# Two-layer transformer trunk: self-attention, memory cross-attention, gated feed-forward, RMS norms

A Trainium2 kernel in Tile, and a series of changes to it. Each change is traced through the code, then its result is given.

`Trunk.run` calls `emit` twice: a planning pass with a `Null` engine object records the order of weight loads, and a second pass emits the instructions. Matrix operands are kept as a float32r high part and a low part, and `feat` sums three matmuls per k-tile into a PSUM bank. Each layer drives a dense generator beside an attention generator through `drive`, which advances a cost clock and runs delayed callbacks. `norm_block` normalizes a block of `h` and transposes it into `uh` and `ul`; `finish` normalizes a projection and adds it to `h`. Semaphores come from the framework's tracking of tile accesses, and tiles that share a tag with one buffer take the slot in turn.

## The inputs

The reference program's inputs, by name, type and shape:

~~~text
x: float32 [1, 512, 1024]
mem: float32 [1, 256, 1024]
positions: int32 [1, 512]
mix_pre_g: float32 [2, 1024]
mix_post_g: float32 [2, 1024]
mem_pre_g: float32 [2, 1024]
mem_kv_g: float32 [2, 1024]
mem_post_g: float32 [2, 1024]
ffn_pre_g: float32 [2, 1024]
ffn_post_g: float32 [2, 1024]
a_w_in: float32 [1, 1024, 3072]
a_w_out: float32 [1, 1024, 1024]
b_w_in: float32 [1, 1024, 3072]
b_w_out: float32 [1, 1024, 1024]
b_lam_q1: float32 [1, 64]
b_lam_k1: float32 [1, 64]
b_lam_q2: float32 [1, 64]
b_lam_k2: float32 [1, 64]
b_sub_g: float32 [1, 128]
c_w_in: float32 [0, 1024, 1280]
c_w_out: float32 [0, 1024, 1024]
c_sink: float32 [0, 16]
x_wq: float32 [2, 1024, 1024]
x_wkv: float32 [2, 1024, 2048]
x_wo: float32 [2, 1024, 1024]
w_gate_up: float32 [2, 1024, 5632]
w_down: float32 [2, 2816, 1024]
~~~

## The kernel

This version passes the check below. Parts that the changes do not touch are left out, as marked.

~~~python
import math
import numpy as np
import concourse.bass as bass
from concourse import mybir
F32 = mybir.dt.float32
F32R = mybir.dt.float32r
BF16 = mybir.dt.bfloat16
I32 = mybir.dt.int32
AF = mybir.ActivationFunctionType
ALU = mybir.AluOpType
AX = mybir.AxisListType
P = 128
S = 512
D = 1024
NB = S // P
DK = D // P
FT = 22
NP = 3
NS = FT - NP
NMEM = 256
EPS = 1e-6
NEG = -1e30
LAM_INIT = 0.8 - 0.6 * math.exp(-0.3)
TWO_PI = 2.0 * math.pi
def _chop(v, bits):
    m, e = math.frexp(v)
    s = 1 << bits
    return math.floor(m * s) / s * 2.0 ** e
# ... lines 29 to 31 left out
MAGIC = 1.5 * 2.0 ** 23
class Null:
    def __getattr__(self, name):
        return Null()
    def __call__(self, *a, **k):
        return Null()
    def __getitem__(self, i):
        return Null()
class Trunk:
    def __init__(self, tc, t, stack):
        self.tc = tc
        self.t = t
        pool = stack.enter_context(tc.tile_pool(name="sb", bufs=1))
        psum = stack.enter_context(
            tc.tile_pool(name="ps", bufs=1, space=bass.MemoryType.PSUM)
        )
        def sb(name, shape, dt=F32):
            return pool.tile(shape, dt, name=name)
# ... lines 50 to 53 left out
        self.R = [pool.tile([P, 2, S], F32R, name=f"r{i}", tag=f"r{i}") for i in range(22)]
# ... lines 55 to 62 left out
        self.pages = [
            pool.tile([P, 7 * S], dt, name=f"page{i}", tag=f"page{i}") for i, dt in ((0, F32), (1, F32R))
# ... lines 65 to 70 left out
        self.bank = [psum.tile([P, S], F32, name=f"bank{i}") for i in range(8)]
    def run(self):
        self.plan = []
        self.nc, self.planning = Null(), True
        self.emit()
        self.nc, self.planning = self.tc.nc, False
        self.emit()
    def page(self, i, name, dt=F32):
        if not self.planning:
            self.pages[i] = self.pool.tile([P, 7 * S], dt, name=name, tag=f"page{i}")
        return self.pages[i]
    def page0(self):
        x = self.pages[0]
        self.raw = [x[:, :D], x[:, D : 2 * D]]
        self.mask = x[:, 2 * D : 2 * D + 896]
        self.junk = x[:, 2 * D + 896 : 2 * D + 896 + S].bitcast(BF16)
    def page1(self):
        x = self.pages[1]
        self.qz = [x[:, i * D : (i + 1) * D].rearrange("p (a b) -> p a b", a=2) for i in range(2)]
        for z in self.qz:
            self.nc.gpsimd.memset(z[64:128, 0].bitcast(F32), 0.0)
            self.nc.gpsimd.memset(z[0:64, 1].bitcast(F32), 0.0)
    def reset(self):
        self.issued = self.loaded = self.taken = self.nring = 0
# ... lines 95 to 105 left out
    def pick(self, what, items):
        i = self.rot.get(what, 0)
        self.rot[what] = i + 1
        return items[i % len(items)]
    def stat(self, n):
        if self.nsmall + n > 160:
            self.nsmall = 0
        a = self.small[:, self.nsmall : self.nsmall + n]
        self.nsmall += n
        return a
    def accbank(self):
        return self.pick("acc", self.accs)
    def sbank(self):
        return self.pick("s", self.sbanks)
    def tbank(self):
        return self.pick("t", self.tbanks)
    def pin(self, on):
        if self.planning:
            return
        if on and self.pinned is None:
            self.pinned = self.tc.manual_schedule(engines={mybir.EngineType.PE})
            self.pinned.__enter__()
        if not on and self.pinned is not None:
            self.pinned.__exit__(None, None, None)
            self.pinned = None
    def later(self, delay, fn):
        self.due.append((self.clock + delay, len(self.due), fn))
    def tick(self, cost):
        self.clock += cost
        while self.due and min(self.due)[0] <= self.clock:
            d = min(self.due)
            self.due.remove(d)
            d[2]()
    def flush(self):
        while self.due:
            d = min(self.due)
            self.due.remove(d)
            d[2]()
    def drive(self, dense, att=None, rate=1.0):
        streams = [dense, att] if att is not None else [dense]
        need = [None] * len(streams)
        done = [0.0] * len(streams)
        live = [True] * len(streams)
        base = [None]
        stuck = 0
        def free(i):
            return live[i] and (need[i] is None or need[i]())
        def step(i):
            try:
                if i == 1 and self.PRIO and not self.planning:
                    with self.tc.high_priority(offset=self.PRIO):
                        x = next(streams[i])
                else:
                    x = next(streams[i])
            except StopIteration:
                live[i] = False
                return
            if callable(x):
                need[i] = x
                return
            need[i] = None
            if i == 1 and base[0] is None:
                base[0] = done[0]
            done[i] += x
            self.tick(x)
        while any(live):
            if len(streams) == 2 and free(1):
                if not free(0) or base[0] is None or done[1] <= (done[0] - base[0]) * rate:
                    step(1)
                    continue
            if free(0):
                step(0)
            elif len(streams) == 2 and live[1] and need[1] is not None and not live[0]:
                need[1] = None
            else:
                stuck += 1
                assert stuck < 100, "stuck"
                self.tick(0.5)
    def split(self, src, hi, lo):
        self.nc.scalar.activation(hi, src, AF.Copy)
        self.nc.vector.tensor_sub(lo, src, hi.bitcast(F32))
    def buffers(self, name):
        if isinstance(name, int):
            return self.wh[name], self.wl[name]
        return [self.R[i].rearrange("p a b -> p (a b)") for i in name]
    def plain(self, i):
        return Null() if self.planning else self.pool.tile([P, D], F32, name=f"m{i}", tag=f"r{i}")
    def restore(self, i):
        if not self.planning:
            self.R[i] = self.pool.tile([P, 2, S], F32R, name=f"r{i}", tag=f"r{i}")
    def staging(self, i):
        return self.extra[i - 2] if i in (2, 3, 4) else self.raw[i % 2]
    def limit(self):
        return len(self.plan) if self.hold is None else self.hold
    def fetch(self, upto):
        while not self.planning and self.loaded < min(upto, self.limit()):
            self.nc.sync.dma_start(self.staging(self.loaded), self.plan[self.loaded][0])
            self.loaded += 1
    def issue(self):
        while not self.planning and self.issued < self.limit():
            i = self.issued
            self.fetch(i + 1)
            src, eng, buf, gate = self.plan[i]
            if buf in self.busy or (gate is not None and not gate()):
                return
            self.busy.add(buf)
            self.issued += 1
            raw = self.staging(i)
            hi, lo = self.buffers(buf)
            if i < 3:
                eng = self.START[i]
            self.nc.scalar.activation(hi, raw, AF.Copy)
            (self.nc.gpsimd if eng else self.nc.vector).tensor_tensor(
                lo, raw, hi.bitcast(F32), ALU.subtract
            )
    def weight(self, src, spare=None, gate=None, eng=0):
        i = self.taken
        self.taken += 1
        if self.planning:
            if spare is None:
                spare = self.nring % 3
                self.nring += 1
            self.plan.append((src, eng, spare, gate))
        self.issue()
        assert self.planning or i < self.issued
        return (*self.buffers(self.plan[i][2]), i)
    def used(self, i):
        self.busy.discard(self.plan[i][2])
        self.issue()
    def gain(self, slot, row):
        self.nc.sync.dma_start(self.g[slot], row.to_broadcast([P, D]))
        return self.g[slot]
    def square(self, src):
        ss = self.stat(1)
        self.nc.scalar.activation(
            self.junk[:, : src.shape[-1]], src, AF.Square, accum_out=ss
        )
        return ss
    def mean(self, ss, add=EPS):
        m = self.stat(1)
        self.nc.gpsimd.tensor_scalar(m, ss, 1.0 / D, add, ALU.mult, ALU.add)
        return m
    def rsqrt(self, m):
        q = self.stat(1)
        self.nc.gpsimd.tensor_tensor(q, m, self.half, ALU.pow)
        return q
    def transposes(self, u, hi, lo):
        nc = self.nc
        tb = self.tbank()
        for k in range(4):
            nc.tensor.transpose(
                tb[:, k * P : (k + 1) * P], u[:, k * P : (k + 1) * P], self.ident
            )
        tv = tb.rearrange("p (k t) -> p k t", k=4)
        nc.scalar.activation(hi, tv, AF.Copy)
        nc.vector.tensor_sub(lo, tv, hi.bitcast(F32))
    def norm_block(self, b, g, delay):
        h = self.h[b]
        ts = slice(b * P, (b + 1) * P)
        r = self.rsqrt(self.mean(self.square(h)))
        for j in range(2):
            js = slice(j * S, (j + 1) * S)
            u = self.pick("un", self.f[5:9])
            self.nc.vector.scalar_tensor_tensor(u, h[:, js], r, g[:, js], ALU.mult, ALU.mult)
            ks = slice(4 * j, 4 * j + 4)
            self.later(
                delay + 0.7 * j,
                lambda u=u, ks=ks: self.transposes(u, self.uh[:, ks, ts], self.ul[:, ks, ts]),
            )
    def feat(self, out, wh, wl, xh, xl, cols):
        nc = self.nc
        wh = wh.rearrange("p (k n) -> p k n", k=DK)
        wl = wl.rearrange("p (k n) -> p k n", k=DK)
        cost = 0.65 if cols.stop - cols.start == S else 0.33
        for k in range(DK):
            nc.tensor.matmul(out, wh[:, k], xh(k)[:, cols], start=k == 0, stop=False)
            nc.tensor.matmul(out, wh[:, k], xl(k)[:, cols], start=False, stop=False)
            nc.tensor.matmul(out, wl[:, k], xh(k)[:, cols], start=False, stop=k == DK - 1)
            yield cost
    def u_h(self, k):
        return self.uh[:, k]
    def u_l(self, k):
        return self.ul[:, k]
    def feats(self, items, halves=0, eng=0, guards=None):
        full = slice(0, S)
        if halves:
            ws = [self.weight(src, eng=eng) for src, _ in items[:halves]]
            banks = self.bank[0:halves]
            self.rot["acc"] = 0
            for c in (slice(0, 256), slice(256, 512)):
                if c.start:
                    self.flush()
                for (src, evac), w, bank in zip(items, ws, banks):
                    yield from self.feat(bank[:, c], *w[:2], self.u_h, self.u_l, c)
                    if c.start:
                        self.used(w[2])
                        evac(bank)
            self.pin(False)
        for n, (src, evac) in enumerate(items[halves:]):
# ... lines 305 to 311 left out
    def close(self, w, ktiles, act, ready, gpost, gnext, spares, between=None, ahead=None):
# ... lines 313 to 365 left out
        for b in range(NB):
            m0[b] = self.mean(self.square(banks[b]))
            nc.vector.tensor_mul(yg[b], banks[b], gpost()[:, :S])
        self.tbanks = self.bank[6:8]
        banks = [self.bank[i] for i in (3, 0, 4, 5)]
        last = []
        for c in range(nchunk):
# ... lines 373 to 376 left out
                self.mark["n1", c] = self.clock
                self.used(wt[2])
                continue
            if c == nchunk - tail:
                self.pin(True)
            last.append((c, self.weight(w[1, c], *spares[1 + c - nchunk + tail])))
        for b in range(NB):
            for c, wt in last:
                yield from mm(b, c, wt, banks[b])
            if b == NB - 1:
                for c, wt in last:
                    self.used(wt[2])
            self.finish(b, banks[b], yg[b], m0[b], gpost(), gnext)
    def finish(self, b, bank, y0, m0, gpost, gnext):
        nc = self.nc
        y1 = self.f[4]
        ss = self.square(bank)
        nc.vector.tensor_mul(y1, bank, gpost[:, S:])
        r = self.rsqrt(self.mean(ss, m0))
        h = self.h[b]
        for j, y in enumerate((y0, y1)):
            js = slice(j * S, (j + 1) * S)
            nc.vector.scalar_tensor_tensor(h[:, js], y, r, h[:, js], ALU.mult, ALU.add)
            if gnext is None:
                nc.sync.dma_start(self.t["out"][b * P : (b + 1) * P, js], h[:, js])
        if gnext is not None:
            self.norm_block(b, gnext(), 5.5)
    def setup(self):
        nc, t = self.nc, self.t
        def x(b):
            nc.sync.dma_start(self.h[b], t["x"][b * P : (b + 1) * P, :])
        self.extra = [self.plain(i) for i in (4, 5, 6)]
        nc.vector.memset(self.half, -0.5)
        self.page0()
        self.page1()
        x(0)
        g = None
        for w in self.FIRST:
            if w == "g":
                g = self.gain(0, t["mix_pre_g"][0:1])
            elif w == "i":
                nc.sync.dma_start(self.ident, t["ident"])
            elif w in "123":
                x(int(w))
            else:
                self.fetch(self.loaded + 1)
        for w in "01w23":
            if w == "w":
                self.issue()
                continue
            b = int(w)
            self.norm_block(b, g, 0.0 if b < 2 else 1.5 * b)
            if b < 2:
                self.flush()
    DIRECT = (7,)
    START = (1, 0, 1)
    FIRST = "i1gww23www"
    def rope_tables(self):
        nc, t = self.nc, self.t
        n = 4 * 8
        pos = self.f[0][:, 0:4].bitcast(I32)
        nc.sync.dma_start(pos, t["positions"])
        inv = self.f[0][:, 8:16]
        nc.sync.dma_start(inv, t["inv"].to_broadcast([P, 8]))
        g = nc.vector
        posf = self.f[0][:, 16:20]
        g.tensor_copy(posf, pos)
        def tl(i):
            return self.f[1][:, i * n : (i + 1) * n]
        ang, kk, khi, klo, r, a, sn, cs = [tl(i) for i in range(8)]
        for b in range(4):
            g.tensor_scalar(ang[:, b * 8 : b * 8 + 8], inv, posf[:, b : b + 1], None, ALU.mult)
        g.tensor_scalar(kk, ang, 1.0 / TWO_PI, None, ALU.mult)
        g.tensor_scalar(kk, kk, MAGIC, None, ALU.add)
        g.tensor_scalar(kk, kk, MAGIC, None, ALU.subtract)
        g.tensor_scalar(khi, kk, 1.0 / 4096, None, ALU.mult)
        g.tensor_scalar(khi, khi, MAGIC, None, ALU.add)
        g.tensor_scalar(khi, khi, MAGIC, None, ALU.subtract)
        g.tensor_scalar(khi, khi, 4096.0, None, ALU.mult)
        g.tensor_tensor(klo, kk, khi, ALU.subtract)
        src = ang
        for c in (C1, C2, C3):
            for q in (khi, klo):
                g.tensor_scalar(a, q, c, None, ALU.mult)
                g.tensor_tensor(r, src, a, ALU.subtract)
                src = r
        lim = 3.1415925
        g.tensor_scalar(r, r, lim, -lim, ALU.min, ALU.max)
        nc.scalar.activation(sn, r, AF.Sin)
        g.tensor_scalar(a, r, -1.0, None, ALU.mult)
        g.tensor_tensor(a, a, r, ALU.max)
        g.tensor_scalar(a, a, -1.0, 0.5 * math.pi, ALU.mult, ALU.add)
        nc.scalar.activation(cs, a, AF.Sin)
        ex = [self.f[i].rearrange("p (b c) -> p b c", b=4) for i in (2, 3)]
        g.memset(ex[0], 1.0)
        g.memset(ex[1], 0.0)
        csv = cs.rearrange("p (b c) -> p b c", b=4)
        snv = sn.rearrange("p (b c) -> p b c", b=4)
        for e in (0, 64):
            for o in (0, 8):
                g.tensor_copy(ex[0][:, :, e + o : e + o + 8], csv)
            g.tensor_scalar(ex[1][:, :, e : e + 8], snv, -1.0, None, ALU.mult)
            g.tensor_copy(ex[1][:, :, e + 8 : e + 16], snv)
        def expand():
            for x, dst in zip(ex, (self.rc, self.rs)):
                tb = self.tbank()
                for b in range(4):
                    nc.tensor.transpose(tb[:, b * P : (b + 1) * P], x[:, b], self.ident)
                nc.vector.tensor_copy(dst, tb)
        self.later(6.0, expand)
    def lambdas(self):
        nc, t = self.nc, self.t
        v = self.f[4][:, 0:256]
        nc.sync.dma_start(v, t["lam"].to_broadcast([P, 256]))
        nc.sync.dma_start(self.gsub, t["sub_g"])
        pr = self.f[4][:, 256:384]
        v4 = v.rearrange("p (a b c) -> p a b c", a=2, b=2)
# ... lines 494 to 496 left out
        s = self.stat(2)
        nc.vector.tensor_reduce(s, pr.rearrange("p (a c) -> p a c", a=2), AX.X, ALU.add)
        e = self.stat(2)
        nc.scalar.activation(e, s, AF.Exp)
        d = self.stat(1)
        nc.vector.tensor_sub(d, e[:, 1:2], e[:, 0:1])
        nc.vector.tensor_scalar(self.lam, d, LAM_INIT, None, ALU.subtract)
        nc.vector.tensor_scalar(self.gsub, self.gsub, 1.0 - LAM_INIT, None, ALU.mult)
    SWAP = [(i ^ 8) if i < 16 else i for i in range(32)]
    def rope(self, bank):
        nc = self.nc
        x, xs = self.pick("rope", [(self.f[4], self.f[5]), (self.f[6], self.f[7])])
        nc.vector.stream_shuffle(xs, bank, self.SWAP)
        nc.vector.tensor_mul(x, bank, self.rc)
        nc.gpsimd.tensor_tensor(xs, xs, self.rs, ALU.mult)
        nc.gpsimd.tensor_tensor(x, x, xs, ALU.add)
        return x
    def stacks(self, p):
        return self.R[16 + 2 * (p % 2)], self.R[17 + 2 * (p % 2)], self.R[20][:, p % 2]
    def half_copies(self, src, st, swap):
        for e in (0, 1):
            a, o = slice(64 * e, 64 * e + 64), slice(64 - 64 * e, 128 - 64 * e)
            self.nc.sync.dma_start(
                st[o if swap else a, e].bitcast(F32), src[a].bitcast(F32)
            )
    def q_stack(self, p, bank):
# ... lines 523 to 527 left out
        if p in self.DIRECT:
            for e in (0, 1):
# ... lines 530 to 532 left out
                nc.vector.scalar_tensor_tensor(
                    st[o, e], x[a], 0.125, st[a, e].bitcast(F32), ALU.mult, ALU.subtract
                )
            self.mark["q", p] = self.clock
# ... lines 537 to 540 left out
        nc.vector.scalar_tensor_tensor(
            lo, x, 0.125, hi.bitcast(F32), ALU.mult, ALU.subtract
        )
        self.half_copies(lo, st, True)
        self.mark["q", p] = self.clock
    def k_stack(self, p, bank):
        nc = self.nc
        _, st, kl = self.stacks(p)
        hi = self.R[21][:, 0]
        x = self.rope(bank)
        nc.scalar.activation(hi, x, AF.Copy)
        self.half_copies(hi, st, False)
        self.half_copies(hi, st, True)
        nc.vector.tensor_sub(kl, x, hi.bitcast(F32))
        self.mark["k", p] = self.clock
    def v_tiles(self, j):
        return self.R[8 + 2 * (j % 2) : 10 + 2 * (j % 2)]
# ... lines 558 to 580 left out
    def scores(self, bank, p, e, qb):
        nc = self.nc
        qs, ks, kl = self.stacks(p)
        ts = slice(qb * P, (qb + 1) * P)
        nc.tensor.matmul(bank, qs[:, e, ts], ks[:, e], start=True, stop=False)
        nc.tensor.matmul(bank, self.qz[p % 2][:, e, ts], kl, start=False, stop=True)
    def p_views(self, pt, qb):
        o = slice((qb % 2) * P, (qb % 2) * P + P)
        return [x.rearrange("p a (b t) -> p (a b) t", b=2)[:, :, o] for x in pt]
    def scale_rows(self, where, x, r):
        nc = self.nc
        if where == "a":
            nc.scalar.activation(x, x, AF.Copy, scale=r)
        elif where == "v":
            nc.vector.tensor_scalar(x, x, r, None, ALU.mult)
        else:
            nc.gpsimd.tensor_tensor(x, x, r.to_broadcast(list(x.shape)), ALU.mult)
    def soft_a(self, p, e, qb):
        nc = self.nc
# ... lines 600 to 604 left out
        nc.vector.tensor_tensor_reduce(
            x, sb, self.mask[:, m0 : m0 + S], -1.0, 3.0e38, ALU.add, ALU.min, nm
        )
        nc.scalar.activation(x, x, AF.Exp, bias=nm, scale=-1.0, accum_out=su)
# ... lines 609 to 611 left out
    def soft_b(self, p, qb):
# ... lines 613 to 615 left out
        for e in (0, 1):
            sb = self.sbank()
            self.scores(sb, p, e, qb)
            c = slice(e, e + 1)
            nc.vector.tensor_reduce(nm[:, c], sb, AX.X, ALU.max, negate=True)
            nc.scalar.activation(xs[e], sb, AF.Exp, bias=nm[:, c], accum_out=su[:, c])
            yield 0.43
# ... lines 623 to 626 left out
        nc.vector.scalar_tensor_tensor(
            xs[0], xs[0], rs[:, 0:1], xs[1], ALU.mult, ALU.add
        )
        return xs[0]
    def pt_pair(self, i):
        return self.R[12:14] if i % 2 == 0 else self.R[14:16]
    def pair_ready(self, p, lag):
        m = self.mark
        return (
            ("k", p) in m
            and ("q", p) in m
            and ("v", p // 2) in m
            and (p < 7 or "mem" in m)
            and self.clock >= max(m["k", p], m["q", p]) + lag
        )
# ... lines 642 to 664 left out
    def pv_b(self, p, half, pt):
# ... lines 666 to 677 left out
        if half:
# ... lines 679 to 681 left out
            def rest():
                ms = self.tbank()
                nc.tensor.matmul(ms, self.ones, sq, start=True, stop=True)
                rt = self.stat(16)
                nc.vector.transpose(r, ms)
                nc.gpsimd.tensor_scalar(
                    rt, r.rearrange("p (b c) -> p b c", c=32)[:, :, 0], EPS, None, ALU.add
                )
                nc.gpsimd.tensor_tensor(rt, rt, self.half.to_broadcast([P, 16]), ALU.pow)
                nc.vector.transpose(
                    r.rearrange("p (b c) -> p b c", c=32),
                    rt[:, :, None].to_broadcast([P, 16, 32]),
                )
                nc.vector.scalar_tensor_tensor(sq, pv, self.gsub, r, ALU.mult, ALU.mult)
                self.split(sq, self.R[p][:, 0], self.R[p][:, 1])
                self.mark["o", p] = self.clock
            self.later(1.5, rest)
    def attention(self, kind):
# ... lines 700 to 708 left out
        for s, (p, e, qb) in enumerate(steps + [(None, None, None)] * 2):
            if p is not None:
# ... lines 711 to 718 left out
                if qb == 3 and e == (1 if kind == 0 else 0):
                    self.mark["s", p] = self.clock
                    if p == 7:
                        self.mark["o", "scores"] = self.clock
            while pend_pv and pend_pv[0][0] <= s:
                _, args = pend_pv.pop(0)
                yield from (self.pv_a(*args) if kind == 0 else self.pv_b(*args))
            while trans and trans[0][0] < s:
                _, tp, te, tqb, x = trans.pop(0)
                half = tqb // 2
# ... lines 729 to 737 left out
    def v0(self):
        return self.ul[:, 0:2]
    def mixer(self, kind, wqk, wv, memory):
# ... lines 741 to 746 left out
        def tile(what, p):
            stack = self.q_stack if what == "q" else self.k_stack
            src = wqk[2 * p + (what == "k")]
            return src, lambda bank: stack(p, bank)
        eng = self.ENG
        seen = self.mark
        def qk(*names):
            items = [tile(w, p) for w, p in names]
            guards = [
                (lambda p=p: ("s", p - 2) in seen) if p >= 2 else None for _, p in names
            ]
            return self.feats(items, 0, eng[0], guards)
        yield from self.feats([tile("q", 0), tile("k", 0), tile("q", 1)], 3)
        if kind == 0:
            for i in (4, 5, 6):
                self.restore(i)
        self.accs = self.bank[0:2]
        self.sbanks = [self.bank[i] for i in (2, 4, 5)]
        for w in self.ORDER.split():
            if w == "m":
                memory()
                continue
            j = int(w[1])
            if w[0] == "v":
                if j >= 2:
                    yield lambda j=j: ("w", 2 * j - 3) in seen
                yield from self.v_quarter(j, wv[j], hd, eng[1])
            elif w[0] == "p":
                yield from qk(("k", j), ("q", j))
            else:
                yield from qk((w[0], j))
    ORDER = "v0 k1 p2 v1 p3 p4 v2 p5 m p6 v3 p7"
    ENG = (1, 0)
    NORM_A = "vpva"
    NORM_B = "aaap"
    def mem_load(self, i):
        nc = self.nc
        g = self.gain(1, self.t["mem_kv_g"][i : i + 1])
        self.mem = [self.g[0], self.g[0] if self.planning else self.plain(7)]
        for b, m in enumerate(self.mem):
            nc.sync.dma_start(m, self.t["mem"][b * P : (b + 1) * P, :])
            r = self.rsqrt(self.mean(self.square(m)))
            nc.vector.scalar_tensor_tensor(m, m, r, g, ALU.mult, ALU.mult)
    def mem_T(self):
        for b, m in enumerate(self.mem):
            ts = slice(b * P, (b + 1) * P)
            for j in range(2):
                hi, lo = [
                    self.R[self.MEM[s][j]].rearrange("p a (b t) -> p (a b) t", b=2)[:, :, ts]
                    for s in (0, 1)
                ]
                self.transposes(m[:, j * S : (j + 1) * S], hi, lo)
                yield 0.45
        self.restore(7)
        self.mark["mem"] = self.clock
    MEM = ((8, 9), (16, 17))
    def memr(self, s, k):
        r = self.R[self.MEM[s][k // 4]]
        return r.rearrange("p a (b t) -> p (a b) t", b=2)[:, k % 4]
    def kv_tiles(self, hd):
        return [self.R[i] for i in ((21, 18), (12, 13), (6, 7), (21, 18))[hd]]
    def x_kv(self, hd, wk, wv, vt=None):
        nc = self.nc
        kt = self.kv_tiles(hd)[0]
        vt = self.kv_tiles(hd)[1] if vt is None else vt
        kb = self.accbank()
        for c in range(2):
            hi, lo, i = self.weight(wk[2 * hd + c])
            yield from self.feat(
                kb[:, c * 256 : c * 256 + 256], hi, lo,
                lambda k: self.memr(0, k), lambda k: self.memr(1, k), slice(0, 256),
            )
            self.used(i)
        self.split(kb, kt[:, 0], kt[:, 1])
        vb = self.accbank()
        ws = [self.weight(wv[hd, kc]) for kc in range(2)]
        for b in range(2):
            out = vb[:, b * 256 : b * 256 + 256]
            ts = slice(b * P, (b + 1) * P)
            for k in range(DK):
                hi, lo = [w.rearrange("p (k n) -> p k n", k=4)[:, k % 4] for w in ws[k // 4][:2]]
                mh, ml = self.memr(0, k)[:, ts], self.memr(1, k)[:, ts]
                nc.tensor.matmul(out, mh, hi, start=k == 0, stop=False)
                nc.tensor.matmul(out, mh, lo, start=False, stop=False)
                nc.tensor.matmul(out, ml, hi, start=False, stop=k == DK - 1)
                yield 0.33
                if b == 1 and k % 4 == 3:
                    self.used(ws[k // 4][2])
        self.split(vb, vt[:, 0], vt[:, 1])
        self.mark["xkv", hd] = self.clock
    def q_tiles(self, hd):
        return self.R[14:16] if hd % 2 else self.R[10:12]
    def x_q(self, hd, wq):
        nc = self.nc
        def evac(i):
            hi, lo = self.q_tiles(hd)[i][:, 0], self.q_tiles(hd)[i][:, 1]
            def fn(bank):
                nc.scalar.activation(hi, bank, AF.Copy, scale=1.0 / 16)
                nc.vector.scalar_tensor_tensor(
                    lo, bank, 1.0 / 16, hi.bitcast(F32), ALU.mult, ALU.subtract
                )
            return fn
        yield from self.feats([(wq[2 * hd + i], evac(i)) for i in range(2)])
        self.mark["xq", hd] = self.clock
    def x_ready(self, hd):
        m = self.mark
        return (
            ("xq", hd) in m
            and ("xkv", hd) in m
            and self.clock >= max(m["xq", hd], m["xkv", hd]) + 2.0
        )
    def x_soft(self, hd, half):
# ... lines 859 to 874 left out
        xv = x.rearrange("p (i k) -> p i k", i=2)
        nc.vector.tensor_reduce(nm, sv, AX.X, ALU.max, negate=True)
        for i in range(2):
            nc.scalar.activation(
# ... lines 879 to 881 left out
        for i in range(2):
            nc.vector.tensor_scalar(xv[:, i], xv[:, i], rs[:, i : i + 1], None, ALU.mult)
        return xv
    def x_trans(self, xv):
        nc = self.nc
        tb = self.tbank()
        for kb in range(2):
            for i in range(2):
                o = kb * 256 + i * P
                nc.tensor.transpose(tb[:, o : o + P], xv[:, i, kb * P : kb * P + P], self.ident)
        pt = self.pick("xpt", self.R[19:21])
        self.split(tb, pt[:, 0], pt[:, 1])
        return pt
# ... lines 895 to 946 left out
    XORDER = "k2 q1 k3 q2 q3"
    PLAIN = (0, 1, 2, 3, 4, 5, 6, 7, 10, 11, 12)
    SPLIT = (
        (19, 20), (8, 9), (14, 15), (18, 21), (16, 17), None, None, (13, 0), (1, 2), (3, 4), (5, 6)
    )
    def a_pair(self, c):
        if self.SPLIT[c] is None:
            k = 2 * (c - 5)
            return self.uh[:, k : k + 2], self.ul[:, k : k + 2]
        return [self.R[i] for i in self.SPLIT[c]]
    def a_split(self, c):
        if c >= len(self.PLAIN):
            return
        src = self.hidden[c].rearrange("p (a b) -> p a b", a=2)
        self.split(src, *self.a_pair(c))
        self.restore(self.PLAIN[c])
        self.mark["a", c] = self.clock
    def a_out(self, f, s, up):
        a = self.hidden[f // 2][:, (f % 2) * S : (f % 2) * S + S]
        self.nc.vector.tensor_mul(a, s, up)
    SUMS = ((14, 15), (18, 21), (8, 9), (16, 17))
    def fold(self, step):
# ... lines 969 to 971 left out
        def join(n):
            i, j = int(n[0]) - 1, int(n[1]) - 1
            ks, ts = slice(4 * j, 4 * j + 4), slice(256 * i, 256 * i + 256)
            nc.gpsimd.tensor_tensor(
                v(r[n]), self.uh[:, ks, ts].bitcast(F32), self.ul[:, ks, ts].bitcast(F32), ALU.add
            )
        def part(src, which):
            hi, lo = [self.R[i].rearrange("p a b -> p (a b)") for i in self.SUMS[which]]
            self.split(src, hi, lo)
        if step == 0:
# ... lines 982 to 984 left out
            part(r["s"], 1)
        elif step == 1:
            nc.vector.tensor_sub(r["22"], r["11"], r["s"])
            part(r["22"], 2)
        elif step == 2:
            nc.vector.tensor_sub(r["11"], r["11"], r["21"])
            part(r["11"], 0)
# ... lines 992 to 994 left out
    def s_load(self, s, g):
# ... lines 996 to 1003 left out
        if g == 0:
            nc.sync.dma_start(x[:, : 2 * S], src[:, 2 * S :])
            nc.gpsimd.dma_start(x[:, :S], c[3], accum_op=ALU.add)
        elif g == 1:
            nc.sync.dma_start(x[:, 3 * S : 4 * S], c[2])
            nc.gpsimd.dma_start(x[:, 3 * S : 4 * S], c[1], accum_op=ALU.add)
        elif g == 2:
            nc.sync.dma_start(x[:, 4 * S : 5 * S], c[0])
        else:
            nc.sync.dma_start(x[:, 6 * S :], c[1])
    def s_sum(self, s, g):
        if s >= NS:
            return
        x = self.pages[(s + 1) % 2]
        c = [x[:, i * S : (i + 1) * S] for i in range(7)]
        a, b = ((0, 6), (2, 4))[g]
        self.nc.vector.tensor_add(c[(2, 5)[g]], c[a], c[b])
    def s_parts(self, s, g):
        if s >= NS:
            return
        x = self.pages[(s + 1) % 2]
        if g < 3:
            b = self.fbuf[g]
            hi, lo, x = self.wh[b], self.wl[b], x[:, g * D : (g + 1) * D]
        else:
            hi, lo, x = self.R[13][:, 0], self.R[13][:, 1], x[:, 6 * S :]
        self.split(x, hi, lo)
    def s_weight(self, n):
        if n == 6:
            w = self.R[13][:, 0], self.R[13][:, 1]
        else:
            b = self.fbuf[n // 2]
            o = slice((n % 2) * S, (n % 2) * S + S)
            w = self.wh[b][:, o], self.wl[b][:, o]
        return [x.rearrange("p (k n) -> p k n", k=4) for x in w]
    def s_act(self, n):
        if isinstance(n, str):
            i, j = int(n[0]) - 1, int(n[1]) - 1
            ks, ts = slice(4 * j, 4 * j + 4), slice(256 * i, 256 * i + 256)
            return self.uh[:, ks, ts], self.ul[:, ks, ts]
        return [self.R[i].rearrange("p a (b t) -> p (a b) t", b=2) for i in self.SUMS[n]]
    def s_product(self, bank, n, act, first=True):
        nc = self.nc
        wh, wl = self.s_weight(n)
        xh, xl = self.s_act(act)
        out = bank[:, :256]
        skip = {"skip_group_check": True}
        for k in range(4):
            nc.tensor.matmul(out, wh[:, k], xh[:, k], start=first and k == 0, stop=False, **skip)
            nc.tensor.matmul(out, wh[:, k], xl[:, k], start=False, stop=False, **skip)
            nc.tensor.matmul(out, wl[:, k], xh[:, k], start=False, stop= k == 3, **skip)
            yield 0.36
    def s_pair(self, s):
        nc = self.nc
        X, Y, Z, V = [
# ... lines 1059 to 1067 left out
        def ahead(g):
            if last:
                if g < 3:
                    self.release(g)
                return
            self.s_parts(s + 1, g)
            self.s_load(s + 3, g)
# ... lines 1075 to 1100 left out
    def release(self, g):
        if self.planning:
            return
        if g == 0:
            self.hold = self.hold_at.get(self.layer + 1)
            self.busy |= set(self.fbuf)
        self.busy.discard(self.fbuf[g])
        self.issue()
    def ffn_up(self, layer, w, ws):
# ... lines 1110 to 1112 left out
        self.layer = layer
        if self.planning:
            self.turn[layer] = self.nring
        n = self.turn[layer] + 2 * NP
# ... lines 1117 to 1130 left out
        def evac(i):
            def fn(bank):
                f = i // 2
                if i % 2 == 0:
                    s = self.pick("silu", self.f[0:3])
                    nc.scalar.activation(s, bank, AF.Silu)
                    keep[f] = s
                else:
                    self.a_out(f, keep[f], bank)
                after(i)
            return fn
        for g in range(4):
            self.s_load(0, g)
        yield from self.feats([(w[i], evac(i)) for i in range(2 * NP)], 3)
        if self.planning:
            self.hold_at[layer] = len(self.plan)
        for s in range(NS):
# ... lines 1148 to 1151 left out
    def emit(self):
        self.reset()
        t = self.t
        def o_act(k):
            return self.R[k][:, 0], self.R[k][:, 1]
        def a_act(k):
            return [x[:, k % 2] for x in self.a_pair(k // 2)]
        def o_ready(k):
            return ("o", k) in self.mark
        def chain(*gens):
            for g in gens:
                yield from g
        G = {}
        def load(slot, name, i):
            G[name] = self.gain(slot, t[name][i : i + 1])
        def get(name):
            return lambda: G[name]
        def has(*key):
            return lambda: key in self.mark
        mixer_spares = [
            ((19, 20), has("o", "scores")),
            (None, None),
            ((10, 11), has("w", 7)),
            ((12, 13), has("w", 7)),
            ((14, 15), has("w", 7)),
        ]
        cross_spares = [
            ((8, 9), has("xkv", 3)),
            ((16, 17), has("xkv", 3)),
            ((12, 13), has("o", 3)),
            ((10, 11), has("o", 5)),
            ((19, 20), has("o", 7)),
        ]
        ffn_spares = [
            (None, None),
            ((7, 10), has("a", 8)),
            ((11, 12), has("a", 10)),
            ((19, 20), has("n1", 0)),
            ((8, 9), has("n1", 1)),
        ]
        self.setup()
        self.rope_tables()
        self.nc.sync.dma_start(self.mask, t["mask"])
        for i in range(2):
            nm = "ab"[i]
            self.mark = {k: v for k, v in self.mark.items() if k[0] == "n1"}
            wq, wk, wv = t["x_wq"][i], t["x_wk"][i], t["x_wv"][i]
            def early(i=i, wk=wk, wv=wv):
                yield lambda: ("s", 6) in self.mark and ("w", 5) in self.mark
                yield from self.mem_T()
                load(0, "mem_pre_g", i)
                yield from self.x_kv(0, wk, wv, self.v0())
            def moved():
                dst = self.kv_tiles(0)[1]
                self.nc.sync.dma_start(dst.bitcast(F32), self.v0().bitcast(F32))
            def memory(i=i):
                self.mem_load(i)
                load(1, "mix_post_g", i)
            dense = chain(
                self.mixer(i, t[f"{nm}_qk"], t[f"{nm}_v"], memory),
                early(),
                self.close(
                    t[f"{nm}_out"], DK, o_act, o_ready, get("mix_post_g"), get("mem_pre_g"),
                    mixer_spares, moved,
                ),
            )
            self.drive(dense, self.attention(i), self.RATE[i])
            load(1, "mem_post_g", i)
            load(0, "ffn_pre_g", i)
            for k in [*range(8), "scores"]:
                self.mark.pop(("o", k))
            dense = chain(
                self.cross(wq, wk, wv),
                self.close(
                    t["x_wo"][i], DK, o_act, o_ready, get("mem_post_g"), get("ffn_pre_g"),
                    cross_spares,
                ),
            )
            self.drive(dense, self.x_attention(), self.RATE[2])
            for k in range(11):
                self.mark.pop(("n1", k), None)
                self.mark.pop(("a", k), None)
            if i == 0:
                self.lambdas()
            load(1, "ffn_post_g", i)
            if i == 0:
                load(0, "mix_pre_g", 1)
            self.drive(
                chain(
                    self.ffn_up(i, t["gate_up"][i], t["gate_up_s"][i]),
                    self.close(
                        t["down"][i], FT, a_act, None, get("ffn_post_g"),
                        get("mix_pre_g") if i == 0 else None, ffn_spares, ahead=self.a_split,
                    ),
                )
# ... lines 1247 to 1249 left out
    EARLY = 2
    READY = 1.0
    PRIO = 200
    RATE = (1.0, 1.0, 0.4)
def feature_tiles(w):
    k, n = w.shape
    return w.reshape(DK, P, n // P, P).transpose(2, 1, 0, 3).reshape(n // P, P, DK * P)
def quarter_tiles(w):
    return (
        w.reshape(2, 4, P, 4, 256).transpose(3, 0, 2, 1, 4).reshape(4, 2, P, 4 * 256)
    )
def row_tiles(w):
    k = w.shape[0]
    return (
        w.reshape(k // 256, 2, P, 2, S).transpose(3, 0, 2, 1, 4).reshape(2, k // 256, P, 2 * S)
    )
def alternate(a, b):
    return np.stack([a, b], 1).reshape((2 * a.shape[0],) + a.shape[1:])
def folded_tiles(g, u):
    n = len(g)
    g, u = [x.reshape(n, P, 2, 4 * P) for x in (g, u)]
    return np.stack([g[:, :, 1], u[:, :, 1], u[:, :, 0], g[:, :, 0]], 2).reshape(n, P, 4 * 4 * P)
# ... lines 1272 to 1284 left out
def layout(i):
# ... lines 1286 to 1290 left out
    }
    for n in ("mix_pre_g", "mix_post_g", "mem_pre_g", "mem_kv_g", "mem_post_g", "ffn_pre_g", "ffn_post_g"):
        r[n] = i[n]
    for n in "ab":
# ... lines 1295 to 1311 left out
def kernel(**inputs):
# ... lines 1313 to 1320 left out
    t = {
        k: nc.dram_tensor(f"in_{k}", v.shape, mybir.dt.from_np(v.dtype), kind="ExternalInput").ap()
        for k, v in arrays.items()
    }
    t["out"] = nc.dram_tensor("out", (S, D), F32, kind="ExternalOutput").ap()
    with tile.TileContext(nc, schedule_with_timeline_sim=True) as tc, ExitStack() as stack:
        Trunk(tc, t, stack).run()
    r = run_bass_kernel_spmd(nc, [{f"in_{k}": v for k, v in arrays.items()}], core_ids=[0])
    return np.asarray(r.results[0]["out"]).reshape(1, S, D)
~~~

## The check

Each version is built for the chip and then run in the instruction-level simulator with its race detector on. The run must end, and the outputs must be finite and agree with the reference within bounds. A version can fail by a data race (a PSUM bank conflict among them), a semaphore race, a deadlock, NaN or inf, wrong values, a read of memory that it has not written, or a refusal by the build. The simulator fills memory that was never written with NaN and refuses most reads of bytes that still belong to an earlier tile. Tile gives a tile its slot at its first write; tiles of one tag take their slots in the order in which the code first writes them, while other ready work may be reordered; a deadlock over slots is found when the kernel is built.

## Change 1, to the kernel above

~~~diff
--- before.py
+++ after.py
@@ -181,6 +181,17 @@
                 stuck += 1
                 assert stuck < 100, "stuck"
                 self.tick(0.5)
+    def boosted(self, gen):
+        while True:
+            try:
+                if self.planning:
+                    x = next(gen)
+                else:
+                    with self.tc.high_priority(offset=self.PRIO):
+                        x = next(gen)
+            except StopIteration:
+                return
+            yield x
     def split(self, src, hi, lo):
         self.nc.scalar.activation(hi, src, AF.Copy)
         self.nc.vector.tensor_sub(lo, src, hi.bitcast(F32))
@@ -1198,7 +1209,7 @@
             wq, wk, wv = t["x_wq"][i], t["x_wk"][i], t["x_wv"][i]
             def early(i=i, wk=wk, wv=wv):
                 yield lambda: ("s", 6) in self.mark and ("w", 5) in self.mark
-                yield from self.mem_T()
+                yield from self.boosted(self.mem_T())
                 load(0, "mem_pre_g", i)
                 yield from self.x_kv(0, wk, wv, self.v0())
             def moved():
~~~

A generator wrapper, `boosted`, is added, and `early` now runs each step of `mem_T` through it, inside `tc.high_priority(offset=self.PRIO)` outside the planning pass. Two things are to be checked: whether the raised priority leaves the slot order of tag `r7`, up to `restore(7)`, free of a circular wait, and whether `boosted` closes its context before each yield and passes on every value that `drive` expects.

Tag `r7` has one buffer. `mem_load` takes it for the second block through `self.plain(7)`, and its DMA is the first write. `mem_T` reads that tile in eight PE transposes, two calls of four. These need only the tile, `self.ident` and a PSUM bank, and their evacuations write `R[8]`, `R[9]`, `R[16]` and `R[17]`. `restore(7)` only calls `tile()`; the slot moves at the first write of the new tile, which waits for those reads. None of the reads waits for the new tile, so no circle forms. Priority chooses among ready work and removes no dependency.

In `boosted` the `with` encloses only `x = next(gen)`, and `yield x` stands after it. `mem_T` yields 0.45 four times; `drive` finds each not callable and ticks outside the context. The fifth `next` runs `restore(7)`, sets `self.mark["mem"]` and raises `StopIteration`, which leaves the `with` and is caught. `early` then continues with `load(0, "mem_pre_g", i)`. Planning takes the branch without a context and sees the same values.

Verdict: it passes the check.

Result: the version passed the check.

## Change 2, on top of change 1

~~~diff
--- before.py
+++ after.py
@@ -273,7 +273,7 @@
     def norm_block(self, b, g, delay):
         h = self.h[b]
         ts = slice(b * P, (b + 1) * P)
-        r = self.rsqrt(self.mean(self.square(h)))
+        r = self.rsqrt(self.square(h))
         for j in range(2):
             js = slice(j * S, (j + 1) * S)
             u = self.pick("un", self.f[5:9])
~~~

In `norm_block`, the row scale `r` is now `rsqrt` of the raw sum of squares from `square(h)`, with the `mean` call removed. Two things are to be checked: whether the consumers of `uh` and `ul` are indifferent to the size of `r`, and whether the argument of `rsqrt` still carries the `1.0 / D` factor and the `EPS` term that the reference applies.

`norm_block` forms `u` as `h[:, js]` times `r` times `g[:, js]`, and `transposes` splits it into `uh` and `ul`. `feat` is linear in them, and `rope` is linear in the bank it gets. A factor c in `r` therefore reaches both q and k, and `scores` multiplies the two, giving c squared. `soft_b` subtracts the row maximum and applies `AF.Exp`, which keeps any factor on the score differences. The feed-forward passes its bank through `AF.Silu`, which is not linear either. The consumers are not indifferent to the size of `r`.

`square(h)` returns the sum of squares over 1024 columns, and `rsqrt` takes that sum directly to the power -0.5. Neither `1.0 / D` nor `EPS` is in the argument, so c is 1/32, `EPS` aside.

Self-attention scores shrink by 1024 and their softmax in `soft_b` is almost uniform over the keys, while `AF.Silu` sees inputs 32 times too small. The rescaling in `finish` corrects the size of a projection, `EPS` aside, but not its direction. `h` receives wrong additions, and the output is finite and wrong.

Verdict: it gives wrong values.

Result: the version gave wrong values.

~~~text
output 0 (1, 512, 1024): relative error 7.685e-01 (under 2e-2 is asked for); farthest at (0, 501, 726): 4.280836582183838 for -5.799691200256348
~~~

## Change 3, to the kernel above

~~~diff
--- before.py
+++ after.py
@@ -243,7 +243,7 @@
         return ss
     def mean(self, ss, add=EPS):
         m = self.stat(1)
-        self.nc.gpsimd.tensor_scalar(m, ss, 1.0 / D, add, ALU.mult, ALU.add)
+        self.nc.vector.tensor_scalar(m, ss, 1.0 / D, add, ALU.mult, ALU.add)
         return m
     def rsqrt(self, m):
         q = self.stat(1)
~~~

The multiply-add in `mean` is issued on the vector engine in place of gpsimd, with operands and operations unchanged. Two things are to be checked: whether the vector `tensor_scalar` accepts an immediate `1.0 / D` together with `add` as either the `EPS` constant or the `m0` column from `finish`, and whether the write of `m` is ordered before the gpsimd `pow` in `rsqrt` reads it.

`mean` passes `1.0 / D` as an immediate, and `add` is either the constant `EPS` or, from `finish`, the `m0` column that `stat(1)` returned, one value per partition. The Trainium skill's page "VectorE: DVE Perf Modes" says that a Vector scalar operand is an fp32 immediate or a [P, 1] operand, and that the engine computes in fp32. The kernel already issues vector `tensor_scalar` with two immediates in `rope_tables` and with a column in `x_soft`. With D = 1024 the product is an exact scaling by 2 to the power -10, so only the addition rounds. The Trainium skill's page "DVE: scalar operands, raw-bit mode, write accounting and state across instructions" adds that an immediate is fp32 whatever the dtype of the other scalar, so an immediate may stand beside a column. Both forms of `add` hold.

`ss` is written by the scalar engine, `m` now by the vector engine, and `q` by gpsimd, whose `ALU.pow` line in `rsqrt` is untouched. All three are columns of `self.small`, whose reads and writes are tracked, so a semaphore wait stands between the write of `m` and the gpsimd read. In `finish` the vector engine reads an `m0` that it wrote itself; that pair is tracked in the same way. No tile is allocated, so no slot order changes.

Verdict: it passes the check.

Result: the version passed the check.
